# A change to a kernel

A Trainium2 kernel in raw Bass for eight cores. Each change is traced through the code before it is run; then its result is given, and at the end why.

## The inputs

From the reference program:

~~~python
D_MODEL = 2048
BATCH = 16
SEQ = 256
DEPTH = 1
DEC_BATCH = 2
DEC_SEQ = 1024
GRID_W = 64
N_DIR = 2
A_W = D_MODEL // 2
B_W = D_MODEL - A_W
DK_A = 128
DV_A = 128
H_A = A_W // DV_A
DV_B = 256
DK_B = DV_B // 2
H_B = B_W // DV_B
CONV_W = 3
CHUNK = 64
FFN = 4 * D_MODEL
EPS = 1e-6
SPLIT_SIZES = (3 * A_W, A_W, N_DIR * H_A, N_DIR * H_A,
               H_B * DK_B, H_B * DK_B, B_W, B_W, N_DIR * H_B, N_DIR * H_B)
PROJ_W = sum(SPLIT_SIZES)
def setup_inputs(seed: int = 0) -> dict:
    key = jax.random.key(seed)
    ks = jax.random.split(key, 32)
    nrm = jax.random.normal
    d = D_MODEL
    dt = jnp.exp(jax.random.uniform(ks[17], (DEPTH, N_DIR, H_A), minval=np.log(1e-3), maxval=np.log(1e-1)))
    return {
        'x_prompt': nrm(ks[0], (BATCH, SEQ, d), jnp.float32),
        'x_sample': nrm(ks[1], (DEC_BATCH, DEC_SEQ, d), jnp.float32),
        'state_delta': 0.05 * nrm(ks[2], (DEC_BATCH, DEPTH, N_DIR, H_A, DK_A, DV_A), jnp.float32),
        'state_mlstm_C': 0.1 * nrm(ks[3], (DEC_BATCH, DEPTH, N_DIR, H_B, DK_B, DV_B), jnp.float32),
        'state_mlstm_n': 0.1 * nrm(ks[4], (DEC_BATCH, DEPTH, N_DIR, H_B, DK_B), jnp.float32),
        'state_mlstm_m': 0.5 * nrm(ks[5], (DEC_BATCH, DEPTH, N_DIR, H_B), jnp.float32),
        'c': nrm(ks[6], (DEC_BATCH, d), jnp.float32),
        'c_ctx': nrm(ks[7], (d,), jnp.float32),
        'w_ada': 0.5 * d ** -0.5 * nrm(ks[8], (DEPTH, d, 6 * d), jnp.float32),
        'b_ada': 0.01 * nrm(ks[9], (DEPTH, 6 * d), jnp.float32),
        'norm_mix_pre': 1.0 + 0.05 * nrm(ks[10], (DEPTH, d), jnp.float32),
        'norm_mix_post': 1.0 + 0.05 * nrm(ks[11], (DEPTH, d), jnp.float32),
        'norm_ffn_pre': 1.0 + 0.05 * nrm(ks[12], (DEPTH, d), jnp.float32),
        'norm_ffn_post': 1.0 + 0.05 * nrm(ks[13], (DEPTH, d), jnp.float32),
        'w_in': d ** -0.5 * nrm(ks[14], (DEPTH, d, PROJ_W), jnp.float32),
        'conv_w': CONV_W ** -0.5 * nrm(ks[15], (DEPTH, 3 * A_W, CONV_W), jnp.float32),
        'a_log': jnp.log(jax.random.uniform(ks[16], (DEPTH, N_DIR, H_A), minval=1.0, maxval=16.0)),
        'dt_bias': dt + jnp.log(-jnp.expm1(-dt)),
        'norm_a': 1.0 + 0.05 * nrm(ks[18], (DEPTH, DV_A), jnp.float32),
        'mlstm_ibias': -1.0 + 0.1 * nrm(ks[19], (DEPTH, N_DIR, H_B), jnp.float32),
        'mlstm_fbias': jax.random.uniform(ks[20], (DEPTH, N_DIR, H_B), minval=3.0, maxval=6.0),
        'norm_b': 1.0 + 0.05 * nrm(ks[21], (DEPTH, DV_B), jnp.float32),
        'w_out': d ** -0.5 * nrm(ks[22], (DEPTH, d, d), jnp.float32),
        'w_ffn1': d ** -0.5 * nrm(ks[23], (DEPTH, d, FFN), jnp.float32),
        'w_ffn2': FFN ** -0.5 * nrm(ks[24], (DEPTH, FFN, d), jnp.float32),
    }
~~~

## The kernel

This version passes the check below. Parts that the changes do not touch are left out, as marked.

~~~python
import numpy as np
import concourse.bass as bass
import concourse.mybir as mybir
from concourse.bass_utils import run_bass_kernel_spmd
F32 = mybir.dt.float32
BF16 = mybir.dt.bfloat16
F32R = mybir.dt.float32r
AF = mybir.ActivationFunctionType
ALU = mybir.AluOpType
AX = mybir.AxisListType
D = 2048
KC = 16
NT = 1280
NE = 512
NO = NT - NE
NTILE = NT // 128
HOFF, HLEN = [0, 512], [512, 256]
FFN = 8192
EPS = 1e-6
BIG = 30000.0
NCORES = 8
NR = 5
QSC = float(128 ** -0.5)
NA = 64
NU = 96
CNAMES = ['ident', 'trif', 'trib', 'onesl', 'onesr', 'maskf', 'maskb', 'm01f', 'm01b']
P_COND, P_BADA, P_NRM, P_CW, P_NAB, P_FLG, P_GP, P_SM, P_MR, NPRM = 0, 32, 128, 192, 264, 267, 269, 317, 325, 328
LANE = [[0, 1, 2, 3, 4, 5, 6, 7], [8, 9, 7, 6, 5, 4, 9, 8]]
# ... lines 29 to 50 left out
def parts(kind):
    return [(512, 1024), (1024, 1280)] if kind in ('q', 'g', 'bq', 'bo0', 'bo1') else [(0, 512), (512, 1024), (1024, 1280)]
def in_row(kinds, h):
    g, at = [], 0
    for kind in kinds:
        for p, (c0, c1) in enumerate(parts(kind)):
            g.append((at // 8, at % 8, 'f%d' % (len(g) % 2), (kind, h, p)))
            at += (c1 - c0) // 128
    return g
# ... lines 60 to 81 left out
def count_fill():
    n = {'f0': 0, 'f1': 0, 'f2': 0}
    pos, bank = {}, {}
    for it in range(-1, 13):
        for s, u, b, g in fill_of(it):
            pos[g] = n[b]
            bank[g] = b
            n[b] += 1
    return pos, bank
FPOS, FBANK = count_fill()
ADA1 = 32
COL = {'q': (0, 1), 'k': (8, 1), 'v': (16, 1), 'g': (24, 1), 'bq': (32, 1), 'bk': (36, 1),
       'bv0': (40, 2), 'bv1': (41, 2), 'bo0': (48, 2), 'bo1': (49, 2)}
def steps_of(g):
    c0, c1 = parts(g[0])[g[2]]
    return (c1 - c0) // 128
def ends():
    e = {}
    for it in range(-1, 11):
        for s, u, b, g in fill_of(it):
            if g[0] in COL:
                at = 8 * (8 * it + s) + u + steps_of(g)
                e.setdefault((at // 8, at % 8), []).append(g)
    return e
ENDED = ends()
def last_uses():
    w = [('out', c, 0, (0,)) for c in range(16)] + [('out', c, 0, (1,)) for c in range(16)]
    w += [('w1', c, 0, (0,)) for c in range(8)]
    for c in range(8, 32):
        w.append(('w1', c, 0, (0, 1)))
        if c % 3 == 1:
            w.append(('w1', c // 3 - 3, 0, (1,)))
    w += [('w2', c, q, (0, 1)) for c in range(16) for q in (1, 0)]
    w += [('w1', c, 0, (0, 1)) for c in range(32, 64)]
    w += [('w2', c, q, (0, 1)) for c in range(14) for q in (2, 3)]
    return w + [('w2', c, q, (p,)) for p in (0, 1) for c in (14, 15) for q in (2, 3)]
LUSE = last_uses()
# ... lines 119 to 137 left out
WL = weight_order()
WI = {k: i for i, (k, at) in enumerate(WL)}
# ... lines 140 to 157 left out
WDONE = used_up()
def build():
    nc = bass.Bass("TRN2", target_bir_lowering=False)
    cat, offs = make_consts()
    NCF = cat.shape[1]
    def din(name, shape):
        return nc.dram_tensor(name, list(shape), F32, kind="ExternalInput").ap()
    def dout(name, shape):
        return nc.dram_tensor(name, list(shape), F32, kind="ExternalOutput").ap()
# ... lines 167 to 177 left out
    st_m = dout("st_m", [8, 5])
    scr_t = nc.dram_tensor("scr_fm", [32, NT], F32)
    scr = scr_t.ap()
    SEMS = {}
    def sem(name):
        if name not in SEMS:
            SEMS[name] = nc.alloc_semaphore(name=name)
        return SEMS[name]
    def sb(name, shape, dtype):
        return nc.alloc_sbuf_tensor(name, list(shape), dtype)
    scopes = []
    def sbs(name, shape, dtype):
        g = nc.sbuf_tensor(name, list(shape), dtype)
        h = g.__enter__()
        scopes[-1].append(g)
        return h
    def close_scope():
        for g in reversed(scopes.pop()):
            g.__exit__(None, None, None)
    PR = sb("prmt", [128, NPRM], F32)
    ONESB = sb("onesb", [128, 128], BF16)
    IDB = sb("identb", [128, 128], BF16)
    EPSC = sb("epsc", [128, 2], F32)
    WB = [sb("wb%d" % i, [128, 16, 128], BF16) for i in range(NR)]
# ... lines 202 to 209 left out
    CF = sbs("cf", [128, NCF], F32)
    hT = sbs("hT", [128, KC, NT], BF16)
    NFL = sbs("nfl", [128, 1], F32)
    CWF = sbs("cwf", [128, 2, 24], F32)
    EM0 = sbs("em0", [128, 8], F32)
    EMF = sbs("emf", [128, 40], F32)
    negA = sbs("negA", [128, 16], F32)
    EG = sbs("eg", [128, NTILE, 2, 24], F32)
    DS = sbs("ds", [128, NTILE, 104], F32)
    OSS = sbs("oss", [128, 6], F32)
    JNK = sbs("jnk", [128, 2, 256], BF16)
    scopes.append([])
    X = sbs("x", [128, KC, NT], F32)
    SQX = [sbs("sqx%d" % i, [128, NT], BF16) for i in range(2)]
    RVX = sbs("rvx", [128, NT], F32)
    close_scope()
    scopes.append([])
    GR = [sbs("graw%d" % i, [128, NO], BF16) for i in range(3)]
    OO = [sbs("oo%d" % i, [128, 6, 128], F32) for i in range(2)]
    OS = sbs("osum", [128, 6, 128], F32)
    STG = [sbs("stg%d" % i, [128, 2, 128], F32) for i in range(2)]
    CIN = [sbs("cin%d" % i, [128, 2, 257], F32) for i in range(2)]
    scopes.append([])
    RAW = [sbs("raw%d" % i, [128, NT], F32) for i in range(2)]
    Y3 = [sbs("ycv%d" % i, [128, NT], F32) for i in range(3)]
    VSB = sbs("vsb", [128, NT], BF16)
    QN = [sbs("qn0", [128, NO], BF16), None]
    KN = [sbs("kn0", [128, NT], BF16), None]
    scopes.append([])
    TZ = sbs("tz", [128, NTILE, 40], F32)
    TG = sbs("tg", [128, NTILE, 40], F32)
    GL = sbs("gl", [128, NTILE, 24], F32)
    LI = sbs("li", [128, NTILE, 8], F32)
    LBT = sbs("lbt", [128, NTILE, 2, 8], F32)
    CS = sbs("cs", [128, NTILE, 24], F32)
    TOT = sbs("tot", [128, NTILE, 2, 24], F32)
    TRX = sbs("trx", [128, NTILE, 72], F32)
    FM = sbs("fm", [32, NT], F32)
    LFT = sbs("lft", [8, NT], F32)
    LIT = sbs("lit", [8, NT], F32)
    CUM = sbs("cum", [8, NT], F32)
    VMX = sbs("vmx", [8, NT], F32)
    ONE8 = sbs("one8", [8, 256], F32)
    MX4 = sbs("mx4", [8, 5], F32)
    MF = sbs("mf", [8, 5], F32)
    EMS = sbs("ems", [8, 5], F32)
    XD = sbs("xd", [8, 8, 5], F32)
    sbs("behind_x", [128, 1280], F32)
    GW = sbs("gw", [128, KC, 48], BF16)
    close_scope()
    SA = [sbs("sa%d" % d, [128, 128], F32) for d in range(2)]
    SAb = [sbs("sab%d" % d, [128, 128], BF16) for d in range(2)]
    UU = [sbs("uu%d" % i, [128, 2, 128], F32) for i in range(2)]
    WT = [sbs("wt%d" % i, [128, 2, 128], BF16) for i in range(2)]
    ATT = [sbs("att%d" % i, [128, 2, 128], BF16) for i in range(3)]
    QG = [sbs("qg%d" % i, [128, 2, 128], BF16) for i in range(3)]
    KD = [sbs("kd%d" % i, [128, 2, 128], BF16) for i in range(3)]
    VN = [sbs("vn%d" % d, [128, 128], BF16) for d in range(2)]
    BC = [sbs("bc%d" % i, [128, 2, 2, 128], F32) for i in range(2)]
    GE = [sbs("ge%d" % i, [128, 2, 4, 128], F32) for i in range(2)]
    KQ = sbs("kkqk", [128, 2, 2, 128], F32)
    MLR = [sbs("mlr%d" % i, [128, 3, 2, 128], F32) for i in range(2)]
    CQP = [sbs("cqp%d" % i, [128, 2, 2, 128], F32) for i in range(2)]
    CHR = [sbs("chr%d" % i, [128, 2, 128], F32) for i in range(2)]
    TTB = sbs("ttb", [128, 2, 128], BF16)
    KBG = [sbs("kbg%d" % i, [128, 2, 128], BF16) for i in range(2)]
    VB = [sbs("vbt%d" % i, [128, 2, 128], BF16) for i in range(2)]
    SD = [sbs("sd%d" % i, [128, 2, 128], F32) for i in range(2)]
    QN[1] = sbs("qn1", [128, NO], BF16)
    KN[1] = sbs("kn1", [128, NT], BF16)
    KT = [sbs("kt%d" % i, [128, NTILE, 128], BF16) for i in range(2)]
    VT = [sbs("vt%d" % i, [128, NTILE, 128], BF16) for i in range(2)]
    close_scope()
    scopes.append([])
    QB = [None, None]
    KBB = [None, None]
    OG = [None, None]
    KTB = [None, None]
    VE = [None, None]
    KBF = sbs("kbf", [128, NT], F32)
    VBR = sbs("vbr", [128, 2, NT], BF16)
    for i in range(2):
        if i == 1:
            HB = [sbs("hb%d" % j, [128, 6, 256], F32) for j in range(2)]
# ... lines 294 to 298 left out
    HS = sbs("hs", [128, 6, 256], F32)
    DW = [sbs("dw%d" % i, [128, 2, 128], BF16) for i in range(2)]
    KP = [sbs("kp%d" % i, [128, 2, 128], BF16) for i in range(2)]
    TM = [sbs("tm%d" % d, [128, 2], F32) for d in range(2)]
    CN = [sbs("cn%d" % d, [128, 257], F32) for d in range(2)]
    CNb = [sbs("cnb%d" % d, [128, 264], BF16) for d in range(2)]
    STGB = [sbs("stgb%d" % i, [128, 2, 257], F32) for i in range(2)]
# ... lines 306 to 310 left out
    FT = sbs("ft", [128, KC, NO], F32)
    RTB = sbs("rtb", [128, 32, NO], BF16)
    RV = [sbs("rv%d" % p, [128, HLEN[p]], F32) for p in range(2)]
    SQT = [sbs("sqt%d" % i, [128, 512], BF16) for i in range(2)]
    RL = [sbs("rl%d" % i, [128, 512], F32) for i in range(2)]
    RLH = [sbs("rlh%d" % i, [128, 512], F32) for i in range(2)]
    close_scope()
    H2 = yT
    PS = {n: nc.alloc_psum_tensor("ps_" + n, [128, 512], F32)
          for n in ('f0', 'f1', 'f2', 'k', 'i', 'j', 's0', 's1')}
    PSD = [PS['s0'], PS['s1']]
    PDC = [PS['i'], PS['j']]
    def cf(name):
        o, n = offs[name]
        return CF[:, o:o + n]
    def par(c0, n=1):
        return PR[:, c0:c0 + n]
    def wb(i):
        return WB[i % NR]
    def rvt(h):
        return RAW[3 * h % 2]
    def sqb(h):
        return RAW[(3 * h + 1) % 2][:].bitcast(BF16)
    def par2(c0, n):
        return PR[:, c0:c0 + n].unsqueeze(2).to_broadcast([128, n, 2])
    def pcol(c0, c1, k):
        return PR[:, c0:c1].unsqueeze(1).to_broadcast([128, k, c1 - c0])
    def tiles(m):
        return (LANE[0][m % 8], LANE[1][m % 8])
    def dirs(m):
        return (0, 0 if m % 8 < 2 else 1)
    def lanes_out(m):
        return (1,) if m % 8 < 4 else (0, 1)
    def outs(d, c):
        return c if d == 1 else 8 * (c // 16) + max(0, c % 16 - 8)
    def own(t, k=1):
        return slice((t - 4) * 128, (t - 4 + k) * 128)
    def opart(p):
        return slice(HOFF[p], HOFF[p] + HLEN[p])
    def evacuated(e, g):
        e.wait_ge(sem(FBANK[g] + '_fr'), FPOS[g] + 1)
    MO = [offs['maskf'][0], offs['maskb'][0]]
    MASKS = CF[:, MO[0]:MO[0] + 768].rearrange("p (d m n) -> p d m n", d=2, m=3)
    GPS = PS['s0'][:, 0:480].rearrange("p (t n) -> p t n", t=NTILE)
    GTR = ['i', 'j', 'f2']
    ADAB = ['k', 's0', 's1', 'f2']
    def sp_first(e):
        e.dma_start(PR[:], prm).then_inc(sem('prm'), 16)
        for q in range(4):
            e.dma_start(X[:, 4 * q:4 * q + 4, :], xT[512 * q:512 * q + 512, :].rearrange("(k p) n -> p k n", p=128)
                        ).then_inc(sem('x%d' % q), 16)
        e.dma_start(CF[:], cst).then_inc(sem('cst'), 16)
    def pool_first(e):
        e.memset(ONESB[:], 1.0)
        e.memset(EPSC[:, 0:1], EPS)
        e.memset(EPSC[:, 1:2], 1.0).then_inc(sem('cons'), 1)
        for i in range(ADA1 + NR):
            if i >= NR:
                e.wait_ge(sem(WDONE[i - NR][0]), WDONE[i - NR][1])
            (kind, c), at = WL[i]
            e.dma_start(wb(i)[:].rearrange("p k n -> p (k n)"), wsrc[kind][c]).then_inc(sem('w%d' % (i % NR)), 16)
            if i == 24:
                e.dma_start(GW[:].rearrange("p k n -> p (k n)"), w_gate).then_inc(sem('gw'), 16)
# ... lines 374 to 421 left out
    def dve_first(e):
# ... lines 423 to 432 left out
        e.wait_ge(sem('cst'), 16)
        e.tensor_copy(IDB[:], cf('ident')).then_inc(sem('idb'), 1)
        e.wait_ge(sem('nega'), 1)
        e.tensor_scalar(negA[:], negA[:], -1.0, None, ALU.mult).then_inc(sem('nega2'), 1)
# ... lines 437 to 453 left out
    def sp_gates(e):
        e.wait_ge(sem('fm'), 3)
        e.dma_start(scr, FM[:]).then_inc(sem('scr'), 16)
        e.wait_ge(sem('mf'), 1)
        e.dma_start(st_m, MF[:]).then_inc(sem('st_m'), 16)
    def pe_gates(e, n, u):
        if (n, u) == (-8, 5):
# ... lines 461 to 479 left out
    def act_gates(e, n, u):
# ... lines 481 to 484 left out
        if (n, u) == (-7, 2):
            e.wait_ge(sem('g_tr'), 1)
            e.activation(FM[:, 0:512], PS['i'][0:32, :], AF.Copy).then_inc(sem('fm'), 1)
            e.activation(FM[:, 512:1024], PS['j'][0:32, :], AF.Copy).then_inc(sem('fm'), 1)
            e.activation(FM[:, 1024:1280], PS['f2'][0:32, 0:256], AF.Copy).then_inc(sem('fm'), 1)
            e.wait_ge(sem('ds'), 1)
            e.activation(EG[:].rearrange("p t c n -> p (t c n)"), TOT[:].rearrange("p t c n -> p (t c n)"), AF.Exp)
# ... lines 492 to 494 left out
            e.activation(DS[:, :, 64:88], DS[:, :, 64:88], AF.Exp)
            e.activation(DS[:, :, 96:104], DS[:, :, 96:104], AF.Exp).then_inc(sem('dse'), 1)
        if (n, u) == (-6, 2):
            e.wait_ge(sem('mf'), 1)
            e.activation(EMS[:], MF[:], AF.Exp, scale=-1.0).then_inc(sem('ems'), 1)
    def dve_gates(e, n, u):
        if (n, u) == (-8, 0):
# ... lines 502 to 509 left out
            e.scalar_tensor_tensor(TZ[:, :, 32:40], GPS[:, :, 40:48], -1.0, pcol(P_GP + 40, P_GP + 48, NTILE),
                                   ALU.mult, ALU.subtract).then_inc(sem('tz'), 1)
        if (n, u) == (-8, 3):
            e.wait_ge(sem('tg'), 3)
# ... lines 514 to 519 left out
        if (n, u) == (-8, 6):
# ... lines 521 to 541 left out
            e.tensor_tensor(DS[:, :, 16:32], CS[:, :, 0:16], LBT[:].rearrange("p t d n -> p t (d n)"), ALU.add)
            e.tensor_tensor(DS[:, :, 80:88], LI[:], CS[:, :, 16:24], ALU.subtract).then_inc(sem('ds0'), 1)
            e.wait_ge(sem('ds0'), 1)
            e.wait_ge(sem('cs'), 2)
# ... lines 546 to 576 left out
        if (n, u) == (-6, 4):
            e.wait_ge(sem('ems'), 1)
            for q in range(5):
                ins = e.tensor_scalar(XD[:, :, q], CF[0:8, offs['ident'][0]:offs['ident'][0] + 8], EMS[:, q:q + 1], None, ALU.mult)
            ins.then_inc(sem('xd'), 1)
        if (n, u) == (-5, 4):
            e.wait_ge(sem('g_em'), 1)
            e.tensor_copy(EMF[:], PS['k'][:, 0:40]).then_inc(sem('emf'), 1)
    SLOTS = range(-8, 102)
    WAT = {}
    for i in range(ADA1 + NR, len(WL)):
        WAT.setdefault(WL[i - NR][1], []).append(i)
    SILU = {(3, 4): ('k', 0), (3, 5): ('q', 0), (3, 6): ('g', 0), (3, 7): ('v', 0), (4, 0): ('g', 1)}
    CWI = [1, 0, 2]
    CONV = {(1, 3): (0, 0), (1, 4): (0, 1), (1, 5): (0, 2), (2, 1): (1, 0), (2, 2): (1, 1), (2, 3): (1, 2),
            (3, 3): (2, 0), (3, 4): (2, 1), (3, 5): (2, 2)}
    FILL = {}
# ... lines 594 to 596 left out
    def sp_mix(e):
        sp_gates(e)
        e.wait_ge(sem('scr'), 16)
        e.wait_ge(sem('dse'), 1)
        for n in SLOTS:
            m = n + 1
            if 0 <= m < NA:
                h = m // 8
                if m >= 2:
                    e.wait_ge(sem('ga'), m - 1)
                    e.wait_ge(sem('geb'), m - 1)
                for d in range(2):
                    src = bass.AP(scr_t, (16 * dirs(m)[d] + 8 + h) * NT + tiles(m)[d] * 128, [[0, 128], [-8 * NT, 2], [1, 128]])
                    e.dma_start(BC[m % 2][:, d], src).then_inc(sem('bc%d' % (m % 2)), 16)
            if -4 <= n < 60 and n % 8 == 4:
                h = n // 8 + 1
                if h >= 2:
                    for d in range(2):
                        e.wait_ge(sem('sd%d' % d), 16 * (h - 2) + 2 + 4 * d)
                e.dma_start(SD[h % 2][:], sdelta[:, h].rearrange("d p n -> p d n")).then_inc(sem('sdl%d' % (h % 2)), 16)
            if 60 <= n < 92 and n % 8 == 4:
                b = n // 8 - 7
                if b >= 2:
# ... lines 620 to 635 left out
    def pool_mix(e):
        for n in SLOTS:
            it, s = n // 8, n % 8
            h = it + 1
            for u in range(8):
# ... lines 641 to 647 left out
                    e.wait_ge(sem('slu'), 3 * h + 2)
                    e.tensor_tensor(sqb(h)[:, 0:NO], Y3[1][:, NE:NT], Y3[1][:, NE:NT], ALU.mult).then_inc(sem('sq'), 1)
                if 0 <= n < NA and u == 3:
                    p = n % 2
                    if n >= 2:
                        e.wait_ge(sem('j_ev'), 6 * (n - 2) + 1)
                    e.wait_ge(sem('kq_sb'), n + 1)
                    e.wait_ge(sem('gea'), n + 1)
                    e.tensor_tensor(MLR[p][:, 0].bitcast(F32R), KQ[:, 0], GE[p][:, :, 0, :], ALU.mult).then_inc(sem('m'), 1)
                    e.tensor_tensor(MLR[p][:, 1].bitcast(F32R), KQ[:, 0], GE[p][:, :, 1, :], ALU.mult)
                    idb = cf('ident').unsqueeze(1).to_broadcast([128, 2, 128])
                    e.tensor_tensor(MLR[p][:, 2].bitcast(F32R), idb, MLR[p][:, 0], ALU.subtract
                                    )._wait_ge(sem('m'), n + 1).then_inc(sem('mlr'), 1)
                if 0 <= n < NA and u == 5:
                    hh, ts = n // 8, tiles(n)
                    if n >= 3:
                        e.wait_ge(sem('kv0'), 2 * (n - 2))
                        e.wait_ge(sem('kv1'), 2 * (n - 2))
                    e.wait_ge(sem('geb'), n + 1)
                    e.wait_ge(sem('qn'), hh + 1)
                    for d in lanes_out(n):
                        ins = e.tensor_tensor(QG[n % 3][:, d, :], QN[hh % 2][:, own(ts[d])], GE[n % 2][:, d, 3, :], ALU.mult)
                    ins.then_inc(sem('qg'), 1)
# ... lines 671 to 763 left out
    def pe_mix(e):
        e.wait_ge(sem('idb'), 1)
        e.wait_ge(sem('mod1'), 4)
        for n in SLOTS:
            if n == -2:
                e.wait_ge(sem('emf'), 1)
                e.wait_ge(sem('dse'), 1)
                e.wait_ge(sem('scr'), 16)
                e.wait_ge(sem('st_m'), 16)
            for u in range(8):
                pe_gates(e, n, u)
                m, ci = n - 2, u // 4
                if 0 <= m < NA and u % 4 == 0:
                    c = 2 * m + ci
                    if ci == 0:
                        e.wait_ge(sem('j_ev'), 6 * m + 6)
                    for d in range(2):
                        e.wait_ge(sem('sd%d' % d), c + 1)
                        e.matmul(PSD[d][:, 0:128], WT[m % 2][:, d, :], SAb[d][:], start=True, stop=True
                                 ).then_inc(sem('ws%d' % d), 1)
                if 0 <= m < NA and u % 4 == 2:
                    c = 2 * m + ci
                    if ci == 0:
                        e.wait_ge(sem('qg'), m + 1)
                        e.wait_ge(sem('ak'), m + 1)
                    for d in range(2):
                        ch = ci if dirs(m)[d] == 0 else 1 - ci
# ... lines 791 to 816 left out
                                 ).then_inc(sem('dc%d' % d), 1)
                m, k = n - 1, u + 1
                if 0 <= m < NA and k <= 6:
                    p = m % 2
                    if k == 1:
                        e.wait_ge(sem('mlr'), m + 1)
                        if m >= 1:
                            e.wait_ge(sem('i_ev'), 6 * m)
                        P, Q = MLR[p][:, 0], MLR[p][:, 1]
                    else:
                        e.wait_ge(sem('i_ev'), 6 * m + k - 1)
                        P, Q = CQP[(k - 1) % 2][:, 1], CQP[(k - 1) % 2][:, 0]
                    R = MLR[p][:, 2] if k == 2 else CHR[(k - 1) % 2][:]
# ... lines 830 to 839 left out
                    if k >= 2:
                        if k > 2 or m >= 1:
                            e.wait_ge(sem('j_ev'), 6 * m + k - 2)
                        for d in range(2):
                            ins = e.matmul(PS['j'][:, d * 128:d * 128 + 128], Q[:, d, :].bitcast(F32R), R[:, d, :].bitcast(F32R),
                                           start=True, stop=True)
                        ins.then_inc(sem('j_mm'), 1)
                if 0 <= m < NA and k == 7:
                    p = m % 2
                    e.wait_ge(sem('kbv'), m + 1)
                    e.wait_ge(sem('i_ev'), 6 * m + 5)
                    e.wait_ge(sem('j_ev'), 6 * m + 5)
                    for d in range(2):
                        ins = e.matmul(PS['i'][:, d * 128:d * 128 + 128], TTB[:, d, :], VB[p][:, d, :], start=True, stop=True)
                    ins.then_inc(sem('i_mm'), 1)
                    for d in range(2):
                        ins = e.matmul(PS['j'][:, d * 128:d * 128 + 128], KBG[p][:, d, :], TTB[:, d, :], start=True, stop=True)
                    ins.then_inc(sem('j_mm'), 1)
                if 0 <= n < NA and u == 1:
                    h, ts = n // 8, tiles(n)
                    if n >= 1:
                        e.wait_ge(sem('kq_sb'), n)
                    e.wait_ge(sem('kn'), h + 1)
                    e.wait_ge(sem('qn'), h + 1)
                    for d in range(2):
                        tk = slice(ts[d] * 128, ts[d] * 128 + 128)
                        ins = e.matmul(PS['k'][:, d * 128:d * 128 + 128], KN[h % 2][:, tk], KN[h % 2][:, tk], start=True, stop=True)
                    for d in lanes_out(n):
                        tk = slice(ts[d] * 128, ts[d] * 128 + 128)
                        ins = e.matmul(PS['k'][:, 256 + d * 128:384 + d * 128], KN[h % 2][:, tk], QN[h % 2][:, own(ts[d])],
                                       start=True, stop=True)
                    ins.then_inc(sem('kq_ps'), 1)
                m = n - 1
                if NA <= m < NU and u == 1:
                    b, ts = m // 8 - 8, tiles(m)
                    if m == NA:
                        e.wait_ge(sem('kq_sb'), NA)
                    else:
                        e.wait_ge(sem('dw'), m - NA)
                    e.wait_ge(sem('kbb'), b + 1)
                    evacuated(e, ('bq', b, 0))
                    evacuated(e, ('bq', b, 1))
                    for d in lanes_out(m):
                        tk = slice(ts[d] * 128, ts[d] * 128 + 128)
                        ins = e.matmul(PS['k'][:, d * 128:d * 128 + 128], KBB[b % 2][:, tk], QB[b % 2][:, own(ts[d])], start=True, stop=True)
                    ins.then_inc(sem('kq_ps'), 1)
                pe_fill(e, n, u)
    def act_mix(e):
        def evac_wait(g):
            e.wait_ge(sem(FBANK[g] + '_ps'), FPOS[g] + 1)
        for n in SLOTS:
# ... lines 891 to 893 left out
            for u in range(8):
# ... lines 895 to 906 left out
                if 0 <= n < NA:
                    p, hh, ts = n % 2, n // 8, tiles(n)
                    if u == 1:
                        e.wait_ge(sem('ga'), n + 1)
                        for d in range(2):
                            cl = dirs(n)[d] * 8 + hh
                            e.activation(GE[p][:, d, 0, :], GE[p][:, d, 0, :], AF.Exp, bias=DS[:, ts[d], cl:cl + 1])
                            ins = e.activation(GE[p][:, d, 1, :], GE[p][:, d, 1, :], AF.Exp, bias=DS[:, ts[d], 16 + cl:17 + cl], scale=-1.0)
                        ins.then_inc(sem('gea'), 1)
                    if u == 2:
                        if n >= 1:
                            e.wait_ge(sem('mlr'), n)
                            e.wait_ge(sem('ak'), n)
                        if len(lanes_out(n)) == 2:
                            e.activation(KQ[:].rearrange("p a d n -> p (a d n)"), PS['k'][:], AF.Copy
                                         )._wait_ge(sem('kq_ps'), n + 1).then_inc(sem('kq_sb'), 1)
                        else:
                            e.wait_ge(sem('kq_ps'), n + 1)
                            e.activation(KQ[:, 0].rearrange("p d n -> p (d n)"), PS['k'][:, 0:256], AF.Copy)
                            e.activation(KQ[:, 1, 1, :], PS['k'][:, 384:512], AF.Copy).then_inc(sem('kq_sb'), 1)
                    if u == 3:
                        if n >= 2:
                            e.wait_ge(sem('qg'), n - 1)
                        d0 = lanes_out(n)[0]
                        e.activation(GE[p][:, d0:2, 3, :], BC[p][:, d0:2, 1, :], AF.Exp)
                        for d in lanes_out(n):
                            cl = dirs(n)[d] * 8 + hh
                            ins = e.activation(GE[p][:, d, 2, :], GE[p][:, d, 2, :], AF.Exp, bias=DS[:, ts[d], cl:cl + 1])
# ... lines 935 to 970 left out
                for g in ENDED.get((n, u), []):
# ... lines 972 to 974 left out
                    if kind in ('k', 'q', 'v'):
# ... lines 976 to 982 left out
                        evac_wait(g)
                        e.activation(RAW[j % 2][:, c0:c1], ps[:, 0:c1 - c0], AF.Copy).then_inc(sem(FBANK[g] + '_fr'), 1)
                if h <= 7 and (s, u) in ((1, 2), (2, 0), (3, 2)):
                    i = s - 1
# ... lines 987 to 995 left out
                    cw = P_CW + 24 + CWI[i] * 8 + h
                    e.activation(Y3[i][:, c0:NT], RAW[(3 * h + i) % 2][:, c0:NT], AF.Copy, scale=PR[:, cw:cw + 1]).then_inc(sem('ctr'), 1)
                if h <= 7 and (s, u) in SILU:
                    kind, p = SILU[(s, u)]
# ... lines 1000 to 1029 left out
                if h <= 7 and (s, u) in ((6, 2), (6, 3)):
# ... lines 1031 to 1034 left out
                    e.activation(VT[h % 2][:, 5 * (u - 2):5 * (u - 2) + 5, :].rearrange("p t n -> p (t n)"),
                                 PS[FBANK[g]][:].bitcast(BF16)[:, 0:640], AF.Copy).then_inc(sem(FBANK[g] + '_fr'), 1)
                if 1 <= it <= 8 and s == 2 and u in (1, 3):
                    if u == 1:
# ... lines 1039 to 1047 left out
                for g in ENDED.get((n, u), []):
# ... lines 1049 to 1052 left out
                    if kind in ('bv0', 'bv1'):
                        evac_wait(g)
                        if gb >= 1 and kind == 'bv0' and p == 0:
                            for i in range(4):
                                e.wait_ge(sem(FBANK[('btv', gb - 1, i)] + '_ps'), FPOS[('btv', gb - 1, i)] + 1)
                        e.activation(VBR[:, int(kind[2]), c0:c1], ps, AF.Copy).then_inc(fr, 1)
                    elif kind == 'bq':
                        evac_wait(g)
                        if gb >= 2:
                            e.wait_ge(sem('nd0'), 8 * (gb - 1))
                            e.wait_ge(sem('nd1'), 16 * (gb - 1))
                        e.activation(QB[gb % 2][:, opart(p)], ps, AF.Copy, scale=QSC).then_inc(fr, 1)
                    elif kind in ('bo0', 'bo1'):
                        evac_wait(g)
# ... lines 1067 to 1069 left out
                if 0 <= b <= 3:
                    if s == 1 and u == 4:
                        if b >= 2:
                            e.wait_ge(sem('kq_ps'), NA + 8 * (b - 1))
                        for p in range(3):
                            evacuated(e, ('bk', b, p))
                        if b == 1:
                            e.wait_ge(sem('qg'), NA)
                        e.activation(KBB[b % 2][:], KBF[:], AF.Copy).then_inc(sem('kbb'), 1)
                    if s == 6 and u == 1:
                        og = OG[b % 2][:].rearrange("p j n -> p (j n)")
# ... lines 1081 to 1106 left out
    def dve_mix(e):
        def evac_wait(g):
            e.wait_ge(sem(FBANK[g] + '_ps'), FPOS[g] + 1)
        for n in SLOTS:
            it, s = n // 8, n % 8
            h, b = it + 1, it - 7
            for u in range(8):
                dve_gates(e, n, u)
                if (n, u) == (0, 0):
                    e.wait_ge(sem('sdl0'), 16)
                    e.tensor_copy(SAb[0][:], SD[0][:, 0, :]).then_inc(sem('sd0'), 1)
# ... lines 1118 to 1218 left out
                if 0 <= m < NA and k <= 6:
                    if k >= 2:
                        e.wait_ge(sem('j_mm'), 6 * m + k - 1)
                        ps = PS['j'][:, 0:256].rearrange("p (d n) -> p d n", d=2)
                        R = MLR[m % 2][:, 2] if k == 2 else CHR[(k - 1) % 2][:]
                        dst = CHR[k % 2][:].bitcast(F32R) if k <= 5 else TTB[:]
                        e.tensor_tensor(dst, R, ps, ALU.add).then_inc(sem('j_ev'), 1)
                if 0 <= m < NA and k == 7:
                    if m >= 2:
                        e.wait_ge(sem('ws0'), 2 * (m - 2) + 2)
                        e.wait_ge(sem('ws1'), 2 * (m - 2) + 2)
                    e.tensor_copy(WT[m % 2][:], PS['j'][:, 0:256].rearrange("p (d n) -> p d n", d=2)
                                  )._wait_ge(sem('j_mm'), 6 * m + 6).then_inc(sem('j_ev'), 1)
                if 0 <= n < NA:
                    p, hh, ts = n % 2, n // 8, tiles(n)
                    if u == 0:
                        if n >= 2:
                            e.wait_ge(sem('mlr'), n - 1)
                            e.wait_ge(sem('ak'), n - 1)
                        e.wait_ge(sem('bc%d' % p), 32 * (n // 2 + 1))
                        mk = MASKS if n % 8 >= 2 else MASKS[:, 0].unsqueeze(1).to_broadcast([128, 2, 3, 128])
                        e.tensor_tensor(GE[p][:, :, 0, :], BC[p][:, :, 0, :], mk[:, :, 0, :], ALU.add)
                        e.tensor_tensor(GE[p][:, :, 1:3, :], BC[p][:, :, 1, :].unsqueeze(2).to_broadcast([128, 2, 2, 128]),
                                        mk[:, :, 1:3, :], ALU.add).then_inc(sem('ga'), 1)
                    if u == 4:
                        for i in range(2):
                            evacuated(e, ('tk', hh, i))
                        if n >= 3:
                            e.wait_ge(sem('kv0'), 2 * (n - 2))
                            e.wait_ge(sem('kv1'), 2 * (n - 2))
                        for d in range(2):
                            cl = 64 + dirs(n)[d] * 8 + hh
                            e.tensor_scalar(KD[n % 3][:, d, :], KT[hh % 2][:, ts[d], :], DS[:, ts[d], cl:cl + 1], None, ALU.mult)
                        e.wait_ge(sem('kq_sb'), n + 1)
                        d0 = lanes_out(n)[0]
                        e.tensor_tensor(ATT[n % 3][:, d0:2, :], KQ[:, 1, d0:2, :], GE[p][:, d0:2, 2, :], ALU.mult
                                        )._wait_ge(sem('geb'), n + 1).then_inc(sem('ak'), 1)
                m = n - 1
                if NA <= m < NU and u == 2:
                    bb, ts = m // 8 - 8, tiles(m)
                    if m >= NA + 2:
                        if outs(0, 2 * (m - NA - 2) + 2) >= 1:
                            e.wait_ge(sem('nd0'), outs(0, 2 * (m - NA - 2) + 2))
                        e.wait_ge(sem('nd1'), 2 * (m - NA - 2) + 2)
                    e.wait_ge(sem('kq_ps'), m + 1)
                    for d in lanes_out(m):
                        cl = 80 + dirs(m)[d] * 4 + bb
# ... lines 1266 to 1293 left out
                if h <= 7 and s == 5 and u == 4:
                    if h >= 2:
                        e.wait_ge(sem('kq_ps'), 8 * (h - 1))
                    e.tensor_tensor(KN[h % 2][:], Y3[0][:], rvt(h)[:], ALU.mult)._wait_ge(sem('rv'), 2 * h + 1).then_inc(sem('kn'), 1)
                if h <= 7 and (s, u) in ((6, 5), (6, 6)):
# ... lines 1299 to 1377 left out
    BK = ['f0', 'f1', 'f2', 's0', 's1']
    GRP = {}
    LASTN = {}
# ... lines 1381 to 1391 left out
    RTN = {x: i + 1 for i, x in enumerate(W1SEQ)}
    def need_rt(c0, p):
        return max(RTN[(c, p)] for c in range(c0, c0 + 16))
    def sp_ffn(e):
# ... lines 1396 to 1405 left out
        e.wait_ge(sem('ys'), 512)
        e.wait_ge(sem('st_m'), 16)
        e.wait_ge(sem('std0'), 512)
        e.wait_ge(sem('std1'), 512)
        e.wait_ge(sem('stc0'), 256)
        e.wait_ge(sem('stc1'), 256)
    def pool_ffn(e):
        for i in WAT[(10 ** 6, 0)]:
            e.wait_ge(sem(WDONE[i - NR][0]), WDONE[i - NR][1])
            key = WL[i][0]
            e.dma_start(wb(i)[:].rearrange("p k n -> p (k n)"), wsrc[key[0]][key[1]]).then_inc(sem('w%d' % (i % NR)), 16)
    def pe_ffn(e):
        sq = [0]
        def norm_part(bank, c, p):
            e.wait_ge(sem('sqf'), sq[0] + 1)
            e.matmul(PS[bank][:, 0:HLEN[p]], ONESB[:], SQT[sq[0] % 2][:, 0:HLEN[p]], start=c == 0, stop=c == 15).then_inc(sem('pn'), 1)
            sq[0] += 1
# ... lines 1423 to 1476 left out
    FNORM = {}
# ... lines 1478 to 1482 left out
        def square(src, p, s1, v1):
            if sq[0] >= 2:
                e.wait_ge(sem('pn'), sq[0] - 1)
            e.activation(SQT[sq[0] % 2][:, 0:HLEN[p]], src, AF.Square)._wait_ge(s1, v1).then_inc(sem('sqf'), 1)
            sq[0] += 1
        rms_n = [0]
        def rms(bank, p):
            rms_n[0] += 1
            e.wait_ge(sem('pn'), sq[0])
            e.activation(RV[p][:], PS[bank][:, 0:HLEN[p]], AF.Ln, scale=1.0 / D, bias=EPSC[:, 0:1]).then_inc(sem('rvd'), 1)
            e.activation(RV[p][:], RV[p][:], AF.Exp, scale=-0.5)._wait_ge(sem('rvd'), rms_n[0]).then_inc(sem('rvf'), 1)
        def h2(c, p):
            e.activation(H2[:, c, opart(p)], RLH[c % 2][:, 0:HLEN[p]], AF.Identity, scale=a2[:, c, p:p + 1], bias=modT[:, 48 + c, p:p + 1]
                         )._wait_ge(sem('rlx'), 16 * p + c + 1).then_inc(sem('h2'), 1)
        def out_square(c, p):
            j, before = GRP[('out', c, 0, p)]
            square(FT[:, c, opart(p)], p, sem('e%d' % j), before + 1)
# ... lines 1500 to 1535 left out
        def bank(g):
            return PS[BK[GRP[g][0]]][:, 0:HLEN[g[3]]]
        def evac(c, p):
            g = ('out', c, 0, p)
            e.tensor_copy(FT[:, c, opart(p)], bank(g))._wait_ge(sem('w_done'), LASTN[g]).then_inc(sem('e%d' % GRP[g][0]), 1)
        def x1_part(c, p):
            e.tensor_tensor(FT[:, c, opart(p)], FT[:, c, opart(p)], RV[p][:], ALU.mult).then_inc(sem('mixn'), 1)
            e.scalar_tensor_tensor(X1[:, c, opart(p)], FT[:, c, opart(p)], g1p[:, c, p:p + 1], X1[:, c, opart(p)], ALU.mult, ALU.add
                                   )._wait_ge(sem('mixn'), 16 * p + c + 1).then_inc(sem('x1d'), 1)
        def h2_part(c, p):
            if p + c >= 2:
                e.wait_ge(sem('h2'), 16 * p + c - 1)
            e.tensor_tensor(RLH[c % 2][:, 0:HLEN[p]], X1[:, c, opart(p)], RV[p][:], ALU.mult).then_inc(sem('rlx'), 1)
        def squares(n1):
            c, p = W1SEQ[n1]
            j, before = GRP[('w1', c, 0, p)]
            e.wait_ge(sem('e%d' % j), before + 1)
            r = RL[n1 % 2][:, 0:HLEN[p]]
            e.tensor_tensor(RTB[:, c % 32, opart(p)], r, r, ALU.mult).then_inc(sem('rt'), 1)
        def w2_evac(c, hs, p):
            g = ('w2', c, hs, p)
            dst = FT[:, c, opart(p)]
            e.wait_ge(sem('w_done'), LASTN[g])
            if hs == 0:
                e.tensor_copy(dst, bank(g)).then_inc(sem('e%d' % GRP[g][0]), 1)
            else:
                e.tensor_tensor(dst, dst, bank(g), ALU.add).then_inc(sem('e%d' % GRP[g][0]), 1)
        def last_part(c, p):
            e.tensor_tensor(FT[:, c, opart(p)], FT[:, c, opart(p)], RV[p][:], ALU.mult).then_inc(sem('ftn'), 1)
            e.scalar_tensor_tensor(FT[:, c, opart(p)], FT[:, c, opart(p)], g2p[:, c, p:p + 1], X1[:, c, opart(p)], ALU.mult, ALU.add
                                   )._wait_ge(sem('ftn'), 16 * p + c + 1).then_inc(sem('ft'), 1)
# ... lines 1567 to 1612 left out
        def _(e):
            sp_first(e)
            sp_mix(e)
            sp_ffn(e)
        @block.scalar
        def _(e):
            act_first(e)
            act_mix(e)
            act_ffn(e)
        @block.vector
        def _(e):
            dve_first(e)
            dve_mix(e)
            dve_ffn(e)
        @block.gpsimd
        def _(e):
            pool_first(e)
            pool_mix(e)
            pool_ffn(e)
        @block.tensor
        def _(e):
            pe_first(e)
            pe_mix(e)
            pe_ffn(e)
    return nc
PROMPT_SEQS = [[0], [1], [2], [3], [4, 5, 6], [7, 8, 9], [10, 11, 12], [13, 14, 15]]
def backwards(core):
    return core in (0, 2)
def turn(v, n):
    return np.concatenate([v[..., n:2 * n], v[..., 0:n]], axis=-1)
def pack(w):
    n = w.shape[1] // 128
    return np.ascontiguousarray(w.reshape(KC, 128, n, 128).transpose(2, 1, 0, 3)).reshape(n, 128, 2048)
def cols(v):
    return v.reshape(-1, 128).T
# ... lines 1648 to 1680 left out
    for core in range(NCORES):
# ... lines 1682 to 1708 left out
_CACHE = {}
# ... lines 1710 to 1725 left out
    for core in range(NCORES):
# ... lines 1727 to 1744 left out
~~~

## The check

Each version is built for the chip and then run in the instruction-level simulator with its race detector on. The run must end, and the outputs must be finite and agree with the reference within bounds. A version can fail by a data race, a semaphore race, a deadlock, NaN or inf, wrong values, a read of memory that it has not written, or a refusal by the build. The simulator fills memory that was never written with NaN and refuses most reads of bytes that still belong to an earlier tile. The race detector takes semaphore waits and drains, with what follows from them, as order. Queue order serves between TensorE's matmuls and transposes, except in the row-tile case below; on another engine it does not order a compute instruction's write after an earlier compute instruction's read, whatever the distance. It also counts as data races, when nothing orders them, two engines on one PSUM bank and 32-partition quadrant, reads included; two matmuls from different row tiles of one tiling mode into one bank and quadrant; and two Pool instructions in which different Q7 cores both read or both write the same 16 partitions, the cores being counted from each operand's start partition. A wait on an engine's compute instruction covers its earlier compute instructions. Most reads of SBUF or PSUM bytes last written under another tensor's name are refused, padding included.

## Change 1, to the kernel above

~~~diff
--- before.py
+++ after.py
@@ -267,7 +267,6 @@
     VN = [sbs("vn%d" % d, [128, 128], BF16) for d in range(2)]
     BC = [sbs("bc%d" % i, [128, 2, 2, 128], F32) for i in range(2)]
     GE = [sbs("ge%d" % i, [128, 2, 4, 128], F32) for i in range(2)]
-    KQ = sbs("kkqk", [128, 2, 2, 128], F32)
     MLR = [sbs("mlr%d" % i, [128, 3, 2, 128], F32) for i in range(2)]
     CQP = [sbs("cqp%d" % i, [128, 2, 2, 128], F32) for i in range(2)]
     CHR = [sbs("chr%d" % i, [128, 2, 128], F32) for i in range(2)]
@@ -351,6 +350,7 @@
         e.wait_ge(sem(FBANK[g] + '_fr'), FPOS[g] + 1)
     MO = [offs['maskf'][0], offs['maskb'][0]]
     MASKS = CF[:, MO[0]:MO[0] + 768].rearrange("p (d m n) -> p d m n", d=2, m=3)
+    PKQ = PS['k'][:].rearrange("p (a d n) -> p a d n", a=2, d=2)
     GPS = PS['s0'][:, 0:480].rearrange("p (t n) -> p t n", t=NTILE)
     GTR = ['i', 'j', 'f2']
     ADAB = ['k', 's0', 's1', 'f2']
@@ -608,8 +608,11 @@
                 for d in range(2):
                     src = bass.AP(scr_t, (16 * dirs(m)[d] + 8 + h) * NT + tiles(m)[d] * 128, [[0, 128], [-8 * NT, 2], [1, 128]])
                     e.dma_start(BC[m % 2][:, d], src).then_inc(sem('bc%d' % (m % 2)), 16)
-            if -4 <= n < 60 and n % 8 == 4:
+            if n == -2 or (0 <= n < 60 and n % 8 == 4):
                 h = n // 8 + 1
+                if h == 0:
+                    e.wait_ge(sem('st_m'), 16)
+                    e.wait_ge(sem('ems'), 1)
                 if h >= 2:
                     for d in range(2):
                         e.wait_ge(sem('sd%d' % d), 16 * (h - 2) + 2 + 4 * d)
@@ -651,13 +654,9 @@
                     p = n % 2
                     if n >= 2:
                         e.wait_ge(sem('j_ev'), 6 * (n - 2) + 1)
-                    e.wait_ge(sem('kq_sb'), n + 1)
-                    e.wait_ge(sem('gea'), n + 1)
-                    e.tensor_tensor(MLR[p][:, 0].bitcast(F32R), KQ[:, 0], GE[p][:, :, 0, :], ALU.mult).then_inc(sem('m'), 1)
-                    e.tensor_tensor(MLR[p][:, 1].bitcast(F32R), KQ[:, 0], GE[p][:, :, 1, :], ALU.mult)
+                    e.wait_ge(sem('m'), n + 1)
                     idb = cf('ident').unsqueeze(1).to_broadcast([128, 2, 128])
-                    e.tensor_tensor(MLR[p][:, 2].bitcast(F32R), idb, MLR[p][:, 0], ALU.subtract
-                                    )._wait_ge(sem('m'), n + 1).then_inc(sem('mlr'), 1)
+                    e.tensor_tensor(MLR[p][:, 2].bitcast(F32R), idb, MLR[p][:, 0], ALU.subtract).then_inc(sem('mlr'), 1)
                 if 0 <= n < NA and u == 5:
                     hh, ts = n // 8, tiles(n)
                     if n >= 3:
@@ -820,6 +819,7 @@
                     p = m % 2
                     if k == 1:
                         e.wait_ge(sem('mlr'), m + 1)
+                        e.wait_ge(sem('lm'), m + 1)
                         if m >= 1:
                             e.wait_ge(sem('i_ev'), 6 * m)
                         P, Q = MLR[p][:, 0], MLR[p][:, 1]
@@ -858,7 +858,8 @@
                 if 0 <= n < NA and u == 1:
                     h, ts = n // 8, tiles(n)
                     if n >= 1:
-                        e.wait_ge(sem('kq_sb'), n)
+                        e.wait_ge(sem('ak'), n)
+                        e.wait_ge(sem('lm'), n)
                     e.wait_ge(sem('kn'), h + 1)
                     e.wait_ge(sem('qn'), h + 1)
                     for d in range(2):
@@ -873,7 +874,7 @@
                 if NA <= m < NU and u == 1:
                     b, ts = m // 8 - 8, tiles(m)
                     if m == NA:
-                        e.wait_ge(sem('kq_sb'), NA)
+                        e.wait_ge(sem('ak'), NA)
                     else:
                         e.wait_ge(sem('dw'), m - NA)
                     e.wait_ge(sem('kbb'), b + 1)
@@ -913,17 +914,6 @@
                             e.activation(GE[p][:, d, 0, :], GE[p][:, d, 0, :], AF.Exp, bias=DS[:, ts[d], cl:cl + 1])
                             ins = e.activation(GE[p][:, d, 1, :], GE[p][:, d, 1, :], AF.Exp, bias=DS[:, ts[d], 16 + cl:17 + cl], scale=-1.0)
                         ins.then_inc(sem('gea'), 1)
-                    if u == 2:
-                        if n >= 1:
-                            e.wait_ge(sem('mlr'), n)
-                            e.wait_ge(sem('ak'), n)
-                        if len(lanes_out(n)) == 2:
-                            e.activation(KQ[:].rearrange("p a d n -> p (a d n)"), PS['k'][:], AF.Copy
-                                         )._wait_ge(sem('kq_ps'), n + 1).then_inc(sem('kq_sb'), 1)
-                        else:
-                            e.wait_ge(sem('kq_ps'), n + 1)
-                            e.activation(KQ[:, 0].rearrange("p d n -> p (d n)"), PS['k'][:, 0:256], AF.Copy)
-                            e.activation(KQ[:, 1, 1, :], PS['k'][:, 384:512], AF.Copy).then_inc(sem('kq_sb'), 1)
                     if u == 3:
                         if n >= 2:
                             e.wait_ge(sem('qg'), n - 1)
@@ -1240,6 +1230,14 @@
                         e.tensor_tensor(GE[p][:, :, 0, :], BC[p][:, :, 0, :], mk[:, :, 0, :], ALU.add)
                         e.tensor_tensor(GE[p][:, :, 1:3, :], BC[p][:, :, 1, :].unsqueeze(2).to_broadcast([128, 2, 2, 128]),
                                         mk[:, :, 1:3, :], ALU.add).then_inc(sem('ga'), 1)
+                    if u == 2:
+                        if n >= 2:
+                            e.wait_ge(sem('j_ev'), 6 * (n - 2) + 1)
+                            e.wait_ge(sem('mlr'), n - 1)
+                        e.wait_ge(sem('gea'), n + 1)
+                        e.wait_ge(sem('kq_ps'), n + 1)
+                        e.tensor_tensor(MLR[p][:, 0].bitcast(F32R), PKQ[:, 0], GE[p][:, :, 0, :], ALU.mult).then_inc(sem('m'), 1)
+                        e.tensor_tensor(MLR[p][:, 1].bitcast(F32R), PKQ[:, 0], GE[p][:, :, 1, :], ALU.mult).then_inc(sem('lm'), 1)
                     if u == 4:
                         for i in range(2):
                             evacuated(e, ('tk', hh, i))
@@ -1249,9 +1247,8 @@
                         for d in range(2):
                             cl = 64 + dirs(n)[d] * 8 + hh
                             e.tensor_scalar(KD[n % 3][:, d, :], KT[hh % 2][:, ts[d], :], DS[:, ts[d], cl:cl + 1], None, ALU.mult)
-                        e.wait_ge(sem('kq_sb'), n + 1)
                         d0 = lanes_out(n)[0]
-                        e.tensor_tensor(ATT[n % 3][:, d0:2, :], KQ[:, 1, d0:2, :], GE[p][:, d0:2, 2, :], ALU.mult
+                        e.tensor_tensor(ATT[n % 3][:, d0:2, :], PKQ[:, 1, d0:2, :], GE[p][:, d0:2, 2, :], ALU.mult
                                         )._wait_ge(sem('geb'), n + 1).then_inc(sem('ak'), 1)
                 m = n - 1
                 if NA <= m < NU and u == 2:
~~~

### Trace

1. The hunks, in order.
 - SBUF: `KQ` (2×2×128 fp32, 2048 B per partition) goes, so every later tensor of that scope, `MLR` to `VT`, moves down by 2048 B.
 - `PKQ` is a view of PSUM bank `k`.
 - SP: the h=0 load into `SD[0]` moves from n=-4 to n=-2, with waits on `st_m` and `ems`.
 - Pool u==3: the two products go, leaving the `MLR[p][:, 2]` subtract behind `m`.
 - PE: `lm` is added at k==1; the kk/qk matmuls wait `ak` and `lm` instead of `kq_sb`; the m==NA case waits `ak`.
 - ACT: the u==2 copies and `kq_sb` go.
 - DVE: a u==2 block writes `MLR` 0 and 1 from `PKQ`; `ATT` reads `PKQ[:, 1]`.

2. Layout. The scope opened before `TZ` closes after `GW`, and `SA` then starts at the same address. Offsets from that address, in bytes per partition, for the gate scope:
 - `TZ` 0, `TG` 1600, `GL` 3200, `LI` 4160, `LBT` 4480, `CS` 5120, `TOT` 6080, `TRX` 8000, `FM` 10880.
 - `LFT` 16000, `LIT` 21120, `CUM` 26240, `VMX` 31360, `ONE8` 36480 to 37504.
 - `MX4`, `MF` and `EMS` take 20 B each, then `XD` 160 B. With no padding `XD` spans 37564 to 37724; with 64 B padding, 37696 to 37856.
 - `behind_x` and `GW` follow, `GW` near 42900 to 44450.

3. The second scope, new: `SA` 0, `SAb` 1024, `UU` 1536, `WT` 3584, `ATT` 4608, `QG` 6144, `KD` 7680, `VN` 9216, `BC` 9728, `GE` 13824, `MLR` 22016, `CQP` 28160, `CHR` 32256, `TTB` 34304, `KBG` 34816, `VB` 35840, `SD[0]` 36864 to 37888, `SD[1]` to 38912, `QN[1]`, `KN[1]` 40448, `KT[0]` 43008. Before the change `SD[0]` was 38912 to 39936, inside `behind_x`. Now it lies over part of `ONE8` and all of `MX4`, `MF`, `EMS` and `XD`, under either padding.

4. Does the moved load wait for all users of those bytes? SP does `sp_gates`, then `wait_ge(sem('scr'), 16)` and `wait_ge(sem('dse'), 1)`. Slots -8 to -3 issue nothing in the printed lines (`0 <= m` is false). At n=-2, n//8 = -1, so h=0, and the waits are `st_m` ≥ 16 and `ems` ≥ 1.
 - `st_m`: the DMA that reads `MF` has finished.
 - `ems`: ACT's `e.activation(EMS[:], MF[:], ...)` has finished, so `EMS` is written.
 - `mf`, waited earlier, puts its DVE producer and everything before that behind SP.

 What uses `EMS` afterwards is DVE at (-6, 4): `wait_ge(sem('ems'), 1)`, then five `tensor_scalar(XD[:, :, q], ..., EMS[:, q:q + 1], ...)`, the last raising `xd`. So DVE's reads of `EMS` and writes of `XD` start from the very increment that releases SP. SP waits for neither `xd`, `g_em` nor `emf`.

5. Could something else order them? The slot number n=-2 is only a position in SP's own program; it holds back no other engine. The `sd` waits in the block apply only for h ≥ 2. The BC load, with its waits, comes at n=-1 and later. Part of `sp_mix` is left out after the `if b >= 2:` line, whose branch is for n ≥ 60; no printed line there adds an order. The left-out `pe_gates` presumably reads `XD` to produce `g_em`, but the DVE pair alone is enough. PE waits `emf` at its own n=-2; that is PE's wait, not SP's.

 The DMA writes partitions 0 to 127 of `SD[0]`, including partitions 0 to 7 where `XD` lives, and DVE writes `XD` there. Two writers, no path between them: after `ems`=1 SP may issue while DVE is anywhere from before its first `XD` write onward. The load's completion does not order DVE's `XD` instructions here: DVE's first wait on `sdl0` is at (0, 0), after `XD`. This is a data race on SBUF, and `EMS` is a second one (DVE read against DMA write).

6. Other shifted tensors. `KT[0]` now overlaps `GW`. `GW` is read by early gate matmuls, whose results pass through `tz`, `mf` and `emf`; the `KT` evacuation follows later PE transposes, and completion of a PE instruction covers earlier ones. `BC`, `GE` and everything earlier keep their addresses. `MLR` and `CQP` are first written in slots 0 and 1, after PE's n=-2 waits. No fault there.

7. Bank `k`. Slot 0: PE writes after `emf`; DVE reads at u==2 after `kq_ps` ≥ 1 and at u==4. Slot 1: PE waits `ak` ≥ 1 and `lm` ≥ 1 before writing. Slot 63 likewise with 63; at m=64, `ak` ≥ 64 covers slot 63's reads. ACT no longer touches the bank here. For slots with only lane 1, `PKQ[:, 1, d0:2]` has d0=1, so the unwritten quarter is not read. The legality holds too: one PSUM input per VectorE instruction, fp32, output in SBUF.

8. `MLR` and `GE` reuse. At n=2, DVE waits `j_ev` ≥ 1 (PE's k==2 reads and DVE's use of `MLR[0][:, 2]` are done) and `mlr` ≥ 1 (Pool's read of `MLR[0][:, 0]`). Rewriting `GE[0]` at n=2, u==0 needs slot 0's `MLR` products finished: `ak` ≥ 1 is a later DVE instruction than `lm`, so it covers them. Pool's dropped `gea` and `kq_sb` waits belonged to operands it no longer reads.

9. A cycle? DVE at slot n, u==2 waits for PE's kq matmuls at u==1, which wait `ak` and `lm` of n-1, both earlier on DVE. PE's k==2 step before them needs `i_ev` 6m+1 and `j_ev` 6m, the latter already past on DVE at that point. PE k==1 of slot n+1 needs `mlr` n+1, which follows `m` at u==2. No cycle appears.

10. Weighing: the PSUM rewrite is ordered throughout. The new `SD[0]` address is not: its load at SP's n=-2 is unordered with DVE's `XD` writes and `EMS` reads, and with `XD`'s later reader. The missing order holds on every schedule and precedes any main-loop work. If the load lands early, a foreign-name read or bad `EMF` values could follow, but the conflicting pair itself is the earlier fault. The forecast is a data race.

Verdict before the run: it fails with a data race (chance of passing: 5 in 100).

### Result

The version failed with a data race.

~~~text
RaceCondition: Single-core race (core 0)
READ(ems) without proper synchronization with prior op WRITE(sd0) that updates sdl0 to 16, but this READ only waited on sdl0 >= 0. The prior op is SDMA packets on HWDGE queue of SP (qSPDynamicHW) engines 0,1,2,3,4,5,6,7,8,9,10,11,12,13,14,15 (#8 on engine 0).
Prior Instruction I-60 :  SP DMACopy out=[dt.float32@sd0_set:[[256, 128], [128, 2], [1, 128]]] in=[dt.float32@sdelta_set:[[128, 128], [131072, 2], [1, 128]]] queue=qSPDynamicHW mode=Copy oob_is_err=True cce_op=AluOpType.bypass single_packet=False ant_dge_precooked=True  update:S[sdl0]+=16
Current Instruction I-4108 : DVE TensorScalarPtr out=[dt.float32@xd_set:[[40, 8], [5, 8]]] in=[dt.float32@cf_set:[[1664, 8], [1, 8]], dt.float32@ems_set:[[5, 8], [1, 1]]] op0=AluOpType.mult reverse0=False op1=AluOpType.bypass reverse1=False apply_transpose=False is_tensor_scalar_addr=False is_scalar_tensor_tensor=False is_tensor_tensor_scan=False negate_second_output=False 
~~~

## Trying a fix

Step 5 names this fault: the message's prior I-60 is SP's SD[0] load raising sdl0 to 16, and current I-4108 is DVE's XD multiply reading EMS. The load must wait for emf, which follows DVE's EMS and XD accesses and, likely through g_em, PE's reads.

~~~diff
--- before.py
+++ after.py
@@ -613,5 +613,5 @@
                 if h == 0:
                     e.wait_ge(sem('st_m'), 16)
-                    e.wait_ge(sem('ems'), 1)
+                    e.wait_ge(sem('emf'), 1)
                 if h >= 2:
                     for d in range(2):
~~~

DVE raises emf at (-5, 4), after all five XD multiplies and its wait on g_em, so SP issues the load after the old users. The st_m wait still covers the MF read. No cycle appears: DVE and PE reach emf before needing sdl0. The remaining risk is the 2048 B shift under the later B scope, whose left-out waits may assume the old addresses. A pass is likelier than not. Chance of passing: 74 in 100.

The patched version passed the check.

The run confirms that the wait on `emf` closes the race and ends without a deadlock; the patched version was not run on a chip. The patch cures the fault and keeps the whole change. It gives up the load's overlap with the `XD` writes and the `EMF` copy. That `g_em` covers PE's reads of `XD` is a guess at left-out lines. Some waits of the later B scope are left out too, so that the 2048 B shift is safe there rests in part on the passing run.

## Why change 1 failed

The rule that decides the case is that a write to reused bytes must be ordered after all their earlier reads and writes. It follows from the code and from the Trainium skill's overview page: the engines run in parallel and synchronize only through semaphores.

Before the change only the address kept this load off `EMS` and `XD`. It was issued at n=-4 with no wait of its own, and `SD[0]` then lay inside `behind_x`, which no printed line uses.

A chip could be harmed as well: the load may replace `EMS` before it is read, or `XD` may overwrite the loaded state; not run.

The trace in hindsight. Steps 2 to 5 decided it: they found the address shift and that `ems` proves a write and not the reads. The offsets recount correctly, `SD[0]` at 36864 to 37888 included. Step 5 led with the `XD` writes and called the `EMS` read "a second one"; the message reports the latter, one missing order behind both. Step 9 left `i_ev` untraced, since no printed line raises it. Step 6's account of the `GW` readers and the `KT` evacuation, and step 5's reader of `XD`, were also inferred. The patched version, changed only in this wait, settles the open doubts on bank `k`, on `MLR` and `GE` reuse, on the other shifted tensors and on a cycle, for the checker.

To carry over. When a buffer is removed from a scope that reuses an earlier scope's bytes, recompute where each later tensor lands, and see that its first write is ordered after every earlier read and write of the old bytes; a wait that covers only the instruction that wrote them leaves their readers open.
